# A change to a kernel

A Trainium2 kernel in Tile. Each change is traced through the code before it is run; then its result is given, and at the end why.

## The inputs

From the reference program:

~~~python
D_MODEL = 2048
BATCH = 1
SEQ = 256
DEPTH = 1
CHUNK = 64
Q_BLOCK = 128
EPS = 1e-6
DN_HEADS = 8
DN_DK = 128
DN_DV = 128
CONV_K = 4
FOX_HEADS = 8
FOX_DH = 128
DN_QK = DN_HEADS * DN_DK
DN_V = DN_HEADS * DN_DV
FOX_W = FOX_HEADS * FOX_DH
MIX_WIDTH = DN_V + FOX_W
CONV_CH = 2 * DN_QK + DN_V
IN_SIZES = (DN_QK, DN_QK, DN_V, DN_V, DN_HEADS, DN_HEADS, FOX_W, FOX_W, FOX_W, FOX_HEADS)
IN_WIDTH = 2 * DN_QK + 2 * DN_V + 2 * DN_HEADS + 3 * FOX_W + FOX_HEADS
N_GROUPS = 4
EXPERTS_PER_GROUP = 8
TOP_K = 2
D_EXPERT = 512
kernel_name = 'hybrid_deltanet_fox_hmoe_block'
_drawn_inputs = setup_inputs
def setup_inputs(seed: int = 0) -> dict:
    key = jax.random.key(seed)
    ks = jax.random.split(key, 24)
    f32 = jnp.float32
    L, D = DEPTH, D_MODEL
    nrm = lambda k_, shape, fan: jax.random.normal(k_, shape, f32) * (fan ** -0.5)
    dt = jax.random.uniform(ks[8], (L, DN_HEADS), f32, 0.001, 0.1)
    return {
        'x': jax.random.normal(ks[0], (BATCH, SEQ, D), f32),
        'c': jax.random.normal(ks[1], (BATCH, D), f32),
        'w_ada': nrm(ks[2], (L, D, 6 * D), D),
        'b_ada': 0.01 * jax.random.normal(ks[3], (L, 6 * D), f32),
        'norm1_g': 1.0 + 0.01 * jax.random.normal(ks[4], (L, D), f32),
        'w_in': nrm(ks[5], (L, D, IN_WIDTH), D),
        'conv_w': nrm(ks[6], (L, CONV_K, CONV_CH), CONV_K),
        'a_log': jnp.log(jax.random.uniform(ks[7], (L, DN_HEADS), f32, 1.0, 16.0)),
        'dt_bias': dt + jnp.log(-jnp.expm1(-dt)),
        'dn_onorm_g': 1.0 + 0.01 * jax.random.normal(ks[9], (L, DN_DV), f32),
        'fox_f_bias': jax.random.uniform(ks[10], (L, FOX_HEADS), f32, 1.0, 3.0),
        'w_out': nrm(ks[11], (L, MIX_WIDTH, D), MIX_WIDTH),
        'norm2_g': 1.0 + 0.01 * jax.random.normal(ks[12], (L, D), f32),
        'w_router_group': nrm(ks[13], (L, D, N_GROUPS), D),
        'b_router_group': 0.01 * jax.random.normal(ks[14], (L, N_GROUPS), f32),
        'w_router_expert': nrm(ks[15], (L, D, N_GROUPS * EXPERTS_PER_GROUP), D),
        'b_router_expert': 0.01 * jax.random.normal(ks[16], (L, N_GROUPS * EXPERTS_PER_GROUP), f32),
        'w1': nrm(ks[17], (L, N_GROUPS, EXPERTS_PER_GROUP, D, D_EXPERT), D),
        'w3': nrm(ks[18], (L, N_GROUPS, EXPERTS_PER_GROUP, D, D_EXPERT), D),
        'w2': nrm(ks[19], (L, N_GROUPS, EXPERTS_PER_GROUP, D_EXPERT, D), D_EXPERT),
        'final_g': 1.0 + 0.01 * jax.random.normal(ks[20], (D,), f32),
    }
def setup_inputs(seed=0):
    import zlib
    import numpy as np
    out = dict(_drawn_inputs(seed))
    spreads = {}
    factors = {'norm1_g': 3.947,
     'dn_onorm_g': 2.68,
     'norm2_g': 3.351,
     'b_router_group': 32.671,
     'b_router_expert': 3.198,
     'final_g': 32.804}
    for name, (base, spread) in spreads.items():
        noise = np.random.default_rng([zlib.crc32(name.encode()), seed]).standard_normal(out[name].shape)
        drawn = base * np.exp(spread * noise) if base else spread * noise
        out[name] = __import__('jax').numpy.asarray(drawn.astype(out[name].dtype))
    for name, factor in factors.items():
        out[name] = (out[name] * factor).astype(out[name].dtype)
    return out
~~~

## The kernel

This version passes the check below. Parts that the changes do not touch are left out, as marked.

~~~python
from contextlib import ExitStack
import concourse.bass as bass
import concourse.tile as tile
from concourse import mybir
from concourse._compat import with_exitstack
F32 = mybir.dt.float32
FR = mybir.dt.float32r
BF = mybir.dt.bfloat16
I32 = mybir.dt.int32
AF = mybir.ActivationFunctionType
OP = mybir.AluOpType
AX = mybir.AxisListType
PSUM = bass.MemoryType.PSUM
P = 128
D = 2048
T = 256
NJ = D // P
IN_W = 7192
ADA_W = 6 * D
NE = 32
DE = 512
EPS = 1e-6
BIG = 1.0e30
SLOTS = 64
RB = 6
RC = 5
WB = 5
LW1 = 2
MP = (2, 2, 1, 1, 1, 1, 0)
ARB = 3
ALAG = 1
AB = 4
R1 = 4
PRI = 400
AE = 2
AA = 1
LP = (0,)
NF = 2
AY = 4
AHEAD = 2
ADA_GAP = -8
C_STEP = 2.8
C_HEAD = 0.27
NS = 10
KQ = 4
MAN = 0
MAN1 = 1
YO = 4
YR = 3
C_INIT = 0.0
ORDER = (0, 1, 2, 3, 4, 5, 6)
JORD = (0, 1, 2, 3)
DB = 4
SY = 1
YD = 4
CB = 2
HP = 1
AC = (1024, 128)
OVP = 8
SA = 1
YF = 3
OY = 4
CAP = SLOTS
O_QA, O_KA, O_VA, O_ZA, O_AB, O_QB, O_KB, O_VB, O_F = 0, 1024, 2048, 3072, 4096, 4112, 5136, 6160, 7184
C_ID, C_STR, C_IO, C_STK, C_TRI, C_NEG, C_FOX, C_LEV = 0, 128, 256, 320, 352, 480, 608, 992
C_LATE, C_W = 320, 992 + 4 * 128
def shape_constants():
# ... lines 68 to 84 left out
    k[:, C_IO:C_IO + 64] = c
    return k
V_C, V_N1, V_CW, V_SH, V_SC, V_W = 0, 16, 32, 128, 144, 160
S_DT, S_AL, S_FB, S_RG, S_RE, S_DN, S_W = 0, 8, 16, 24, 28, 60, 188
@with_exitstack
def block_kernel(ctx: ExitStack, tc: tile.TileContext, x, w_ada, w_in, w_out, w_router, w1, w3, w2,
                 vecs, rows, small, consts, out, dbg=None):
    nc = tc.nc
    dbg = dbg or {}
    def dump(name, ap):
        if name in dbg:
            nc.gpsimd.dma_start(dbg[name], ap)
    cp = ctx.enter_context(tc.tile_pool(name="cp", bufs=1))
    V = cp.tile([P, V_W], F32, name="V")
    SM = cp.tile([P, S_W], F32, name="SM")
    KC = cp.tile([P, C_LATE], F32, name="KC")
    MOD = cp.tile([P, 3, 512], F32, name="MOD")
# ... lines 102 to 105 left out
    ones = cp.tile([P, P], F32, name="ones")
    nc.vector.memset(ones, 1.0)
    nhalf = cp.tile([P, 16], F32, name="nhalf")
    nc.gpsimd.memset(nhalf, -0.5)
    phalf = cp.tile([P, 16], F32, name="phalf")
    nc.gpsimd.memset(phalf, 0.5)
    nc.gpsimd.memset(MOD, 0.0)
    hst = ExitStack()
    hpool = hst.enter_context(tc.tile_pool(name="hpool", bufs=1, side="right"))
    wst = ExitStack()
    fst = ExitStack()
    fm = fst.enter_context(tc.tile_pool(name="fm", bufs=1))
    fr = fst.enter_context(tc.tile_pool(name="fr", bufs=1))
    fw = fst.enter_context(tc.tile_pool(name="fw", bufs=1))
    ps_acc = wst.enter_context(tc.tile_pool(name="ps_acc", bufs=4, space=PSUM))
    ps_ada = wst.enter_context(tc.tile_pool(name="ps_ada", bufs=1, space=PSUM))
    front = ExitStack()
    ps_s = front.enter_context(tc.tile_pool(name="ps_s", bufs=3, space=PSUM))
    kp = front.enter_context(tc.tile_pool(name="kp", bufs=1))
    pst1 = ExitStack()
    p1 = pst1.enter_context(tc.tile_pool(name="p1", bufs=1))
    def slot(name, dt=F32):
        return fm.tile([P, 1024], dt, name=name, tag="s4", bufs=NS)
    K = kp.tile([P, C_W - C_LATE], F32, name="K")
    def kc(c0, n):
        return K[:, c0 - C_LATE:c0 - C_LATE + n]
    triu = kc(C_TRI, P)
    xq = [[slot("xq") for u in range(2)] for t in range(2)]
# ... lines 134 to 136 left out
    nc.scalar.dma_start(K, consts[:, C_LATE:])
    nc.scalar.dma_start(SM, small.partition_broadcast(P))
    nc.gpsimd.dma_start(MOD[0:P:32], rows[:, 0:3])
    S2 = cp.tile([P, NJ], F32, name="S2")
    sc_t = cp.tile([P, NJ], F32, name="sc_t")
# ... lines 142 to 144 left out
    cbc = p1.tile([P, NJ, 32], F32, name="cbc")
    nc.vector.tensor_copy(cbc, sc_t[:, :, None].to_broadcast([P, NJ, 32]))
    def rsq(dst, ss, scale, n, e=nhalf):
        nc.gpsimd.tensor_scalar(dst, ss, scale, EPS, op0=OP.mult, op1=OP.add)
        nc.gpsimd.tensor_tensor(dst, dst, e[:, :n], op=OP.pow)
    dummy = fw.tile([P, 1024], F32, name="dummy", tag="wL", bufs=3)
    ssx = cp.tile([P, 2], F32, name="ssx")
    ssp = cp.tile([P, 2, 2], F32, name="ssp")
    for t in range(2):
        for u in range(2):
            nc.scalar.activation(dummy, xq[t][u], AF.Square, accum_out=ssp[:, t, u:u + 1])
    nc.vector.tensor_reduce(ssx, ssp, axis=AX.X, op=OP.add)
    rx = cp.tile([P, 2], F32, name="rx")
# ... lines 158 to 162 left out
    def x_transpose(j):
        pt = ps_s.tile([P, T], F32, name="pt", tag="s")
        for t in range(2):
            nc.tensor.transpose(pt[:, t * P:(t + 1) * P], xq[t][j // 8][:, j % 8 * P:(j % 8 + 1) * P], ident)
        nc.scalar.activation(xT[j // 4][:, j % 4], pt, AF.Copy)
    w_ada_r = w_ada.rearrange("(j p) c -> p j c", p=P)
    def ada_load(g, n, q):
        wt = p1.tile([P, 4, 512], F32, name="mt", tag="mt", bufs=R1)
        c0 = g * D + n * 512
        nc.sync.dma_start(wt, w_ada_r[:, 4 * q:4 * q + 4, c0:c0 + 512])
        return wt
    M1 = cp.tile([P, 2, NJ], F32, name="M1")
    hH = hpool.tile([P, NJ, T], FR, name="hH")
    hL = hpool.tile([P, NJ, T], FR, name="hL")
    def ada_dve(wt, acc, q):
        for i in range(4):
            j = 4 * q + i
            if j == 0:
                nc.vector.tensor_scalar(acc, wt[:, i], sc_t[:, j:j + 1], None, op0=OP.mult)
            else:
                nc.vector.scalar_tensor_tensor(acc, wt[:, i], sc_t[:, j:j + 1], acc, op0=OP.mult, op1=OP.add)
    def mod_T(n):
        ps = ps_ada.tile([P, 512], F32, name="ada", tag="ada")
        mrow = p1.tile([P, 512], F32, name="mrow", tag="mrow", bufs=2)
        arow = p1.tile([P, 512], F32, name="arow", tag="arow", bufs=2)
# ... lines 188 to 200 left out
    def mod_fin(n):
        src = rows_1[n]
        pt = ps_s.tile([P, 2, 4], F32, name="ptm", tag="s")
        for k, row, sel in ((1, src[0], kc(C_STK, 1)), (0, src[1], ones[:, 0:1])):
            for b in range(4):
                nc.tensor.matmul(pt[:, k, b:b + 1], row[:, b * P:(b + 1) * P], sel, start=True, stop=True)
# ... lines 207 to 211 left out
        for j in range(4 * n, 4 * n + 4):
            hf = p1.tile([P, T], F32, name="hf", tag="hf", bufs=3)
# ... lines 214 to 221 left out
    def ada_get():
        g, j, u = ada_todo.pop(0)
        wt = fp.tile([P, 1024], F32, name="at", tag="at", bufs=ARB)
        clock[1] += 1.455
        nc.sync.dma_start(wt, w_ada[j * P:(j + 1) * P, g * D + u * 1024:g * D + (u + 1) * 1024])
        ada_got.append((g, j, u, wt))
    def ada_use():
        g, j, u, wt = ada_got.pop(0)
        if j == 0 and u == 0:
            aacc[g] = fp.tile([P, 2048], F32, name="aacc", tag="aacc", bufs=1)
# ... lines 232 to 247 left out
        if j == NJ - 1 and u == 1:
            lazy.append(ada_sum(g, aacc[g]))
    def ada_some(k):
        for _ in range(k):
            if ada_todo:
                ada_get()
            if len(ada_got) > ALAG or (ada_got and not ada_todo):
                ada_use()
    def ada_sum(g, acc):
        for _ in range(AY):
            yield 1
        ps = ps_ada.tile([P, 512], F32, name="ada2", tag="ada")
        for i in range(4):
            nc.tensor.matmul(ps[32 * i:32 * i + 32], ones[:, 0:32], acc[:, i * 512:(i + 1) * 512],
                             start=True, stop=True, tile_position=(0, 32 * i))
        m = MOD[:, mod_col[g]]
        nc.vector.tensor_tensor(m, ps, m, op=OP.add)
        if g == 3:
            nc.gpsimd.dma_start(S2, m[0:P:32].rearrange("i (q j) -> i q j", j=NJ))
            nc.gpsimd.dma_start(m[0:P:32], rows[:, 3])
        done.add(("ada", g))
    w_in_r = w_in.rearrange("(j p) c -> p j c", p=P)
# ... lines 270 to 272 left out
    def pump():
        if urgent and next(urgent[0], None) is None:
            urgent.pop(0)
        while len(active) < NF:
            ready = [h for h in heads if all(k in done for k in h[0])]
            if not ready:
                break
            heads.remove(ready[0])
            active.append(ready[0][1])
        for _ in range(min(HP, len(active))):
            g = active.pop(0)
            r = next(g, None)
            if r is not None:
                active.append(g)
                clock[0] += r
        for g in list(lazy):
            if next(g, None) is None:
                lazy.remove(g)
    def drain_urgent():
        while urgent:
            pump()
    def wait_for(*keys):
        while not all(k in done for k in keys):
            yield 0
# ... lines 297 to 306 left out
    def w_load():
        src, c0, j0 = w_todo.pop(0)
        raw = fr.tile([P, 2, 512], F32, name="wr", tag="wr", bufs=WB)
        clock[1] += 1.455
        nc.sync.dma_start(raw, src[:, j0:j0 + 2, c0:c0 + 512])
        w_raw.append((j0, raw))
    def w_next():
        while len(w_ready) <= AHEAD and (w_raw or w_todo):
# ... lines 315 to 317 left out
            H = fw.tile([P, 2, 512], FR, name="wH", tag="wH", bufs=AHEAD + 1)
            L = fw.tile([P, 2, 512], FR, name="wL", tag="wL", bufs=AHEAD + 1)
# ... lines 320 to 324 left out
            w_count[0] += 1
            w_ready.append((j0, H, L))
        return w_ready.pop(0)
    def acc_pair(pool, tag):
        return [pool.tile([P, 512], F32, name="acc", tag=tag) for _ in range(2)]
    def halves(a, form):
        if form == "B":
            return a
        a = [u.rearrange("p (b t) -> p b t", b=2) for u in a]
        return [a[b // 2][:, b % 2] for b in range(4)]
    def step(acc, form, lh, ll, first, last, before=None):
        acc = halves(acc, form)
        for _ in range(2):
# ... lines 338 to 353 left out
    def ada_n():
        while ada_todo and clock[1] + 2.9 * ADA_GAP < clock[0]:
            g, j, u = ada_todo[0]
            if j == 0 and u == 0 and g != 2 and ("ada", ada_prev[g]) not in done:
                if ada_got:
                    ada_use()
                return
            ada_some(1)
    ada_prev = {4: 2, 3: 4, 5: 3}
    def ada_finish(g):
        while ("ada", g) not in done:
            if ada_todo and ada_todo[0][0] == g or ada_got and ada_got[0][0] == g:
                ada_some(1)
            pump()
    hHb = [hH[:, 4 * b:4 * b + 4] for b in range(4)]
    hLb = [hL[:, 4 * b:4 * b + 4] for b in range(4)]
    def proj(form, lh=None, ll=None, before=None):
        acc = acc_pair(ps_acc, "acc")
        for q in range(4):
            step(acc, form, lh or hHb, ll or hLb, 0, NJ - 1, before)
            ada_n()
        drain_urgent()
        return halves(acc, form)
    wab = p1.tile([P, NJ, 32], F32, name="wab")
    nc.gpsimd.memset(wab, 0.0)
    order = ExitStack()
    order.enter_context(tc.manual_schedule(engines={mybir.EngineType.PE}))
    acc_k = acc_pair(ps_acc, "acc")
    rot = [acc_pair(ps_acc, "acc"), acc_pair(ps_s, "s")]
    spill = {}
    def spilled(name, c, b, acc):
        form = "T" if c < 3 else "B"
        step(acc, form, hHb, hLb, 4 * b, 4 * b + 3)
        if b == 0:
            spill[name] = slot("spill")
        for u in range(2):
            sl = spill[name][:, u * 512:(u + 1) * 512]
            if b == 0:
                nc.scalar.activation(sl, acc[u], AF.Copy)
            else:
                nc.vector.tensor_tensor(sl, sl, acc[u], op=OP.add)
    early = ("k", "q", "v", "z0", "z1", "vb0", "vb1")
    for _ in mod_T(0):
# ... lines 397 to 401 left out
    for b in range(3):
# ... lines 403 to 414 left out
        if b == 1:
            nc.gpsimd.dma_start(wab[:, :, 0:16], w_in_r[:, :, O_AB:O_AB + 16])
            nc.gpsimd.dma_start(wab[:, :, 16:24], w_in_r[:, :, O_F:O_F + 8])
    order.close()
    b_now[0] = 3
    gp = ps_s.tile([P, T], F32, name="gp", tag="s")
# ... lines 421 to 425 left out
    gs = kp.tile([P, T], F32, name="gs")
    nc.scalar.activation(gs, gp, AF.Copy)
    pst1.close()
    fp = front.enter_context(tc.tile_pool(name="fp", bufs=1, reuse_waits="tile"))
    mixH, mixL = [None] * 4, [None] * 4
    def mix(i):
        for m in (mixH, mixL):
            if m[i // 4] is None:
                m[i // 4] = slot("mix", FR).rearrange("p (h t) -> p h t", h=4)
        return mixH[i // 4][:, i % 4], mixL[i // 4][:, i % 4]
    dnh = fp.tile([P, P], F32, name="dnh")
    beta = fp.tile([P, 2, 8], F32, name="beta")
    gl = fp.tile([P, 2, 32], F32, name="gl")
    lf = fp.tile([P, 2, 32], F32, name="lf")
    ngc = fp.tile([P, 2, 8], F32, name="ngc")
    gx = fp.tile([P, 8], F32, name="gx")
    grow = fp.tile([32, 2, T], F32, name="grow")
    s_count = [0]
    def s_tile(shape, name):
        s_count[0] += 1
        if s_count[0] % 4 == 0 and SA:
            return ps_ada.tile(shape, F32, name=name, tag="ada")
        return ps_s.tile(shape, F32, name=name, tag="s")
    def gates():
# ... lines 450 to 454 left out
        G = fp.tile([P, 2, 32], F32, name="G")
        nc.vector.tensor_copy(G, gq)
        W = fp.tile([P, 2, 16], F32, name="W")
# ... lines 458 to 462 left out
        E1 = fp.tile([P, 2, 16], F32, name="E1")
        E2 = fp.tile([P, 2, 16], F32, name="E2")
        E3 = fp.tile([P, 2, 16], F32, name="E3")
        al = fp.tile([P, 8], F32, name="al")
        eb = fp.tile([P, 2, 8], F32, name="eb")
# ... lines 468 to 485 left out
        for _ in range(8):
# ... lines 487 to 494 left out
        pr = s_tile([P, 2, T], "pr")
# ... lines 496 to 503 left out
    def head_data(name, w, bufs):
        return fp.tile([P, w, T], F32, name=name, tag=name, bufs=bufs)
    def conv_silu(ps, blk, dst):
        acc = fp.tile([P, T], F32, name="cacc", tag="cacc", bufs=CB)
        cw = V[:, V_CW:V_CW + 96]
        nc.scalar.activation(acc, ps, AF.Copy, scale=cw[:, 72 + blk:73 + blk])
        for s in range(1, 4):
            tap = (3 - s) * 24 + blk
            nc.vector.scalar_tensor_tensor(acc[:, s:], ps[:, :T - s], cw[:, tap:tap + 1], acc[:, s:],
                                           op0=OP.mult, op1=OP.add)
        th = fp.tile([P, T], F32, name="cth", tag="cth", bufs=2)
        nc.scalar.activation(th, acc, AF.Tanh, scale=0.5)
        nc.vector.scalar_tensor_tensor(dst, th, 1.0, acc, op0=OP.add, op1=OP.mult)
    live = {"kq": 0, "dec": 0, "vT": 0}
    def head_tile(got, i, name, shape, bufs):
        if i not in got:
            while live[name] >= bufs:
                yield 0
            live[name] += 1
            got[i] = fp.tile(shape, F32, name=name, tag=name, bufs=bufs)
    kqs, vts = {}, {}
    def kq_tile(i):
        return head_tile(kqs, i, "kq", [P, 2, T], KQ)
    def conv_gen(acc, blk, gr, which, key):
        for h in range(4):
            i = 4 * gr + h
            if which < 2:
                yield from kq_tile(i)
                dst = kqs[i][:, which]
            else:
                yield from head_tile(vts, i, "vT", [P, T], 4)
                dst = vts[i]
            conv_silu(acc[h], blk + h, dst)
            yield 1
        done.add(key)
    gz = {}
    def z_gen(gr):
        for t in range(2):
            g = spill[f"z{gr}"][:, t * 512:(t + 1) * 512].rearrange("p (h d) -> p h d", h=4)
            gz[gr, t] = g
            for u in range(2):
                zs = g[:, 2 * u:2 * u + 2]
                th = fp.tile([P, 2, P], F32, name="zth", tag="cth", bufs=2)
                nc.scalar.activation(th, zs, AF.Tanh, scale=0.5)
                nc.vector.scalar_tensor_tensor(th, th, 1.0, zs, op0=OP.add, op1=OP.mult)
                nc.gpsimd.tensor_tensor(zs, th, dnh[:, None, :].to_broadcast([P, 2, P]), op=OP.mult)
                yield 1
        done.add(("z", gr))
    def dn_group(gr):
        ss = fp.tile([P, 4, 2, 2], F32, name="ss", tag="ss", bufs=2)
        vs = fp.tile([P, 4, 2], F32, name="vs", tag="vs", bufs=2)
        br2 = fp.tile([P, 4, 2], F32, name="br2", tag="br2", bufs=2)
        sqs = fp.tile([P, 4, 2], F32, name="sqs", tag="sqs", bufs=2)
        sq2 = fp.tile([P, 4, 2], F32, name="sq2", tag="sq2", bufs=2)
        def norms():
            yield from wait_for("gates", ("kq", gr, 0), ("kq", gr, 1))
            for h in range(4):
# ... lines 561 to 564 left out
                sq = fp.tile([P, P], F32, name="sq", tag="sq", bufs=1)
                for w in range(2):
                    for t in range(2):
                        nc.scalar.activation(sq, pt[:, w, t], AF.Square, accum_out=ss[:, h, w, t:t + 1])
                yield 1
            nc.gpsimd.tensor_scalar(ss, ss, 1.0, 4.0 * EPS, op0=OP.mult, op1=OP.add)
            rr = fp.tile([P, 4, 2, 2], F32, name="rr", tag="rr", bufs=2)
# ... lines 572 to 581 left out
            done.add(("norm", gr))
        urgent.append(norms())
        lazy.append(dn_pre(gr, br2))
        for h in range(4):
            heads.append(([("inv", gr), ("kq", gr, 2)], dn_head(gr, gr * 4 + h, vs[:, h], sqs[:, h], sq2[:, h], h)))
    dcs, inv = {}, {}
    def dec_tile(i):
        yield from head_tile(dcs, i, "dec", [P, 6, P], DB)
    def blk(i):
        return kc(C_LEV + i * P, P)[:, None, :].to_broadcast([P, 2, P])
    def dn_pre(gr, br2s):
        yield from wait_for("gates", ("norm", gr))
        A = fp.tile([64, 16, 16], F32, name="A16", tag="A16", bufs=1)
        X = fp.tile([64, 16, 16], F32, name="X16", tag="X16", bufs=1)
        for h in range(4):
# ... lines 597 to 624 left out
            md = fp.tile([P, 2, P], F32, name="md", tag="on", bufs=2)
            nc.gpsimd.tensor_tensor(md, dec[:, 0:5:4], blk(0), op=OP.mult)
            yield 1
            mc = fp.tile([P, 2, 16], F32, name="mc16", tag="mc16", bufs=2)
# ... lines 629 to 635 left out
        for _ in range(YD):
            yield 1
        for i in range(14, -1, -1):
            n = 15 - i
            tm = fp.tile([64, 15, 15], F32, name="tm16", tag="cth", bufs=2)
# ... lines 641 to 645 left out
        sc = fp.tile([P, 4, 2, 16], F32, name="sc16", tag="sc16", bufs=1)
# ... lines 647 to 650 left out
        for _ in range(YD):
# ... lines 652 to 654 left out
    def dn_head(gr, hd, vs, sqs, sq2, hx):
        vT, AM = vts[hd], dcs[hd]
        S = fp.tile([P, 2, P], F32, name="S", tag="S", bufs=NF)
# ... lines 658 to 664 left out
        Mt = fp.tile([P, 2, P], F32, name="Mt", tag="Mt", bufs=NF)
# ... lines 666 to 670 left out
        vr = fp.tile([P, 2, P], F32, name="vr", tag="vr", bufs=NF)
        for t in range(2):
            nc.scalar.activation(vr[:, t], psv[:, t], AF.Copy, scale=vs[:, t:t + 1])
        for lv in range(1, 4):
# ... lines 675 to 679 left out
            Y = fp.tile([P, 4, P], F32, name="Y", tag="Y", bufs=NF)
# ... lines 681 to 687 left out
        w = fp.tile([P, 2, P], F32, name="w", tag="w", bufs=NF)
# ... lines 689 to 704 left out
        so = fp.tile([P, 2], F32, name="so", tag="so", bufs=3)
        sq = fp.tile([P, P], F32, name="sqo", tag="sq", bufs=1)
        for t in range(2):
            nc.scalar.activation(sq, pso[:, t], AF.Square, accum_out=so[:, t:t + 1])
        yield from wait_for(("z", gr))
        on = fp.tile([P, 2, P], F32, name="on", tag="on", bufs=2)
# ... lines 711 to 716 left out
        for _ in range(YO):
# ... lines 718 to 720 left out
        for _ in range(YO):
# ... lines 722 to 731 left out
    def fox_evac(acc, gr, which):
        for h in range(4):
            i = 8 + 4 * gr + h
            yield from kq_tile(i)
            nc.scalar.activation(kqs[i][:, which], acc[h], AF.Copy, scale=float(P) ** -0.5 if which else 1.0)
            yield 1
        done.add(("fqk", gr, which))
    def fox_head(gr, hd):
# ... lines 740 to 751 left out
        mx = fp.tile([P, 2], F32, name="mx", tag="mx", bufs=2)
        nc.vector.tensor_reduce(mx[:, 0:1], lg[:, 0:P], axis=AX.X, op=OP.max, negate=True)
        nc.vector.tensor_reduce(mx[:, 1:2], lg[:, P:], axis=AX.X, op=OP.max, negate=True)
        sm = fp.tile([P, 2], F32, name="sm", tag="sm", bufs=2)
        nc.scalar.activation(lg[:, 0:P], lg[:, 0:P], AF.Exp, bias=mx[:, 0:1], accum_out=sm[:, 0:1])
        nc.scalar.activation(lg[:, P:], lg[:, P:], AF.Exp, bias=mx[:, 1:2], accum_out=sm[:, 1:2])
        nc.vector.reciprocal(sm, sm)
        nc.vector.tensor_scalar(lg[:, 0:P], lg[:, 0:P], sm[:, 0:1], None, op0=OP.mult)
        nc.vector.tensor_scalar(lg[:, P:], lg[:, P:], sm[:, 1:2], None, op0=OP.mult)
        for _ in range(YF):
# ... lines 762 to 778 left out
    clock[:] = [0.0, C_INIT]
    lazy.append(gates())
    for c in range(7):
        if c == 0:
            step(acc_k, "T", hHb, hLb, 0, NJ - 1)
            urgent.append(conv_gen(halves(acc_k, "T"), blk0[0], 0, 0, ("kq", 0, 0)))
        else:
            spilled(early[c], c, 3, rot[c - 1] if c < 3 else acc_pair(ps_acc, "acc"))
            if c < 3:
                urgent.append(conv_gen(halves([spill[early[c]][:, u * 512:(u + 1) * 512] for u in range(2)], "T"),
                                       blk0[c], 0, c, ("kq", 0, c)))
            if c == 2:
                dn_group(0)
            if c in (3, 4):
                lazy.append(z_gen(c - 3))
        ada_n()
    for c in ORDER:
        acc = proj("T")
        if c < 3:
            urgent.append(conv_gen(acc, blk0[c] + 4, 1, c, ("kq", 1, c)))
            if c == 1:
                dn_group(1)
        else:
            gr, which = (c - 3) // 2, 1 - (c - 3) % 2
            urgent.append(fox_evac(acc, gr, which))
            if which == 0:
                for h in range(4):
                    heads.append(([("fqk", gr, 0), ("fqk", gr, 1)], fox_head(gr, gr * 4 + h)))
    dump("MOD", MOD)
    hst.close()
    xp = ctx.enter_context(tc.tile_pool(name="xp", bufs=1, side="right", reuse_waits="tile"))
    X2 = xp.tile([P, 2, D], F32, name="X2")
    for t in range(2):
        nc.scalar.dma_start(X2[:, t], x[t * P:(t + 1) * P])
    comb = xp.tile([P, 2, NE], F32, name="comb")
    posm = xp.tile([P, 2, NE], F32, name="posm")
    cof = xp.tile([P, 2, NE], F32, name="cof")
    cnt = xp.tile([P, 1], I32, name="cnt")
    def flush(j0):
        if j0 % 4 == 0:
            while not all(("hd", i) in done for i in range(j0, j0 + 4)):
                pump()
    acc = proj("B", mixH, mixL, flush)
    for g in (2, 4, 3, 5):
        ada_finish(g)
    front.close()
    hq = ctx.enter_context(tc.tile_pool(name="hq", bufs=1, side="right", reuse_waits="tile"))
    h2p = hq.tile([P, 2, NJ, P], F32, name="h2p")
    ring2 = ctx.enter_context(tc.tile_pool(name="ring2", bufs=RB, side="right", reuse_waits="tile"))
    lst = ExitStack()
    wp = lst.enter_context(tc.tile_pool(name="wp", bufs=1, side="right", reuse_waits="tile"))
    ps_w = lst.enter_context(tc.tile_pool(name="ps_w", bufs=1, space=PSUM, reuse_waits="tile"))
    RW = wp.tile([P, 512], F32, name="RW")
    nc.gpsimd.memset(RW, 0.0)
    nc.scalar.dma_start(RW[0:P:32], rows[:, 4])
    WR = wp.tile([P, NJ, 36], F32, name="WR")
    nc.scalar.dma_start(WR, w_router[:, 0])
    WP = slot("WP")[:, 0:NJ * 36].rearrange("p (j e) -> p j e", j=NJ)
    nc.scalar.dma_start(WP, w_router[:, 1])
    nc.vector.scalar_tensor_tensor(MOD[:, 1], MOD[:, 1], 1.0, RW, op0=OP.add, op1=OP.mult)
    def bcast(src, n, pool, tag, bufs):
        b = pool.tile([P, 512], F32, name="bc", tag=tag, bufs=bufs)
        nc.gpsimd.partition_broadcast(b, src[32 * n:32 * n + 1])
        return b
    sp = wp.tile([P, 2, 4], F32, name="sp")
    rs = wp.tile([P, T], F32, name="rs")
    nc.gpsimd.memset(rs, 0.0)
    stk = wp.tile([P, 36], F32, name="stk")
    nc.vector.tensor_tensor(stk, ident[:, 0:36], ident[:, 64:100], op=OP.add)
    pre = ps_w.tile([P, T], F32, name="pre", tag="pre")
    def mix_out(n, acc, g1b, G2b):
        xg = [wp.tile([P, 512], F32, name="xg", tag="xg", bufs=2) for _ in range(2)]
        for t in range(2):
            xs = X2[:, t, n * 512:(n + 1) * 512]
            tmp = wp.tile([P, 512], F32, name="tmp", tag="tmp", bufs=2)
            nc.vector.tensor_tensor(tmp, acc[t], g1b, op=OP.mult)
            nc.vector.tensor_tensor(xs, xs, tmp, op=OP.add)
            sq5 = wp.tile([P, 512], F32, name="sq5", tag="sq5", bufs=1)
            nc.scalar.activation(sq5, xs, AF.Square, accum_out=sp[:, t, n:n + 1])
            nc.gpsimd.tensor_tensor(xg[t], xs, G2b, op=OP.mult)
            nc.scalar.activation(h2p[:, t, :, 32 * n:32 * n + 32].rearrange("p j q -> p q j"),
                                 xg[t].rearrange("p (q j) -> p q j", j=NJ), AF.Copy)
        for _ in range(OY):
            yield 1
        for k2 in range(2):
            pt = ps_w.tile([P, 2, T], F32, name="ptr", tag="w", bufs=2)
            for t in range(2):
                for a in range(2):
                    k = 2 * k2 + a
                    nc.tensor.transpose(pt[:, a, t * P:(t + 1) * P], xg[t][:, k * P:(k + 1) * P], ident)
            xt = wp.tile([P, 2, T], F32, name="xt", tag="xt", bufs=2)
            nc.scalar.activation(xt, pt, AF.Copy)
            yield 1
            for a in range(2):
                m = 4 * n + 2 * k2 + a
                nc.tensor.matmul(pre[64 * a:64 * a + 36], WR[:, m], xt[:, a], start=m < 2, stop=m >= NJ - 2,
                                 tile_position=(0, 64 * a))
            yield 1
    for n in range(4):
        g1b = bcast(MOD[:, 0], n, wp, "g1b", 2)
        G2b = bcast(MOD[:, 1], n, wp, "G2b", 2)
        if n:
            acc = proj("B", mixH, mixL)
        urgent.append(mix_out(n, acc, g1b, G2b))
        if n == 1:
            pc = ps_w.tile([P, 2, 64], F32, name="pc", tag="w", bufs=2)
            for j in range(NJ):
                nc.tensor.matmul(pc[0:1, 0, 0:36], S2[:, j:j + 1], WP[:, j], start=j == 0, stop=j == NJ - 1)
            cr = wp.tile([1, 36], F32, name="cr")
            nc.scalar.activation(cr, pc[0:1, 0, 0:36], AF.Copy)
            nc.tensor.matmul(pc[:, 1, 0:36], ones[0:1], cr, start=True, stop=True)
            con = wp.tile([P, 36], F32, name="con")
            nc.vector.tensor_tensor(con, pc[:, 1, 0:36], SM[:, S_RG:S_RG + 36], op=OP.add)
    while lazy or urgent:
        pump()
    fst.close()
    est = ExitStack()
    gp2 = ctx.enter_context(tc.tile_pool(name="gp2", bufs=1, reuse_waits="tile"))
    ep = est.enter_context(tc.tile_pool(name="ep", bufs=1, reuse_waits="tile"))
    r2 = xp.tile([P, 2], F32, name="r2")
    nc.vector.tensor_reduce(r2, sp, axis=AX.X, op=OP.add)
    rsq(r2, r2, 1.0 / D, 2)
    R = wp.tile([P, 2, 36], F32, name="R")
    nc.scalar.activation(rs[0:36], pre[0:36], AF.Copy)
    nc.vector.tensor_copy(rs[64:100], pre[64:100])
    rq = ps_w.tile([P, 2, 36], F32, name="rq", tag="w", bufs=2)
# ... lines 905 to 911 left out
    def col(name, n=1, dt=F32):
        return ep.tile([P, 2, n], dt, name=name)
    def first_max(v, n, name):
        mx = col("mx" + name)
        nc.vector.tensor_reduce(mx, v, axis=AX.X, op=OP.max)
        c = col("c" + name, n)
        nc.vector.tensor_tensor(c, v, mx.to_broadcast([P, 2, n]), op=OP.is_ge)
        nc.vector.scalar_tensor_tensor(c, c, -100.0, KC[:, None, C_IO:C_IO + n].to_broadcast([P, 2, n]),
                                       op0=OP.mult, op1=OP.add)
        mi = col("mi" + name)
        nc.vector.tensor_reduce(mi, c, axis=AX.X, op=OP.min)
        nc.vector.tensor_tensor(c, c, mi.to_broadcast([P, 2, n]), op=OP.is_equal)
        return mx, c
    GLv = R[:, :, 0:4]
    mxg, ohg = first_max(GLv, 4, "g")
# ... lines 927 to 931 left out
    el4 = ep.tile([P, 2, 4, 8], F32, name="el4")
# ... lines 933 to 949 left out
    sel = ep.tile([P, 2, 4, 8], F32, name="sel")
    nc.vector.tensor_tensor(sel, ohb, sel8[:, :, None, :].to_broadcast([P, 2, 4, 8]), op=OP.mult)
    pk = ps_w.tile([P, 3, NE], F32, name="pk", tag="w", bufs=2)
# ... lines 953 to 961 left out
    nc.vector.tensor_tensor(comb.rearrange("p t (g e) -> p t g e", g=4), ohb,
                            oh1[:, :, None, :].to_broadcast([P, 2, 4, 8]), op=OP.mult)
    okm = col("okm", NE)
    nc.vector.tensor_scalar(okm, pk[:, 0:2], float(CAP), None, op0=OP.is_lt)
    nc.vector.tensor_tensor(cof, comb, okm, op=OP.mult)
# ... lines 967 to 970 left out
    mc = ep.tile([P, 1], F32, name="mc")
# ... lines 972 to 974 left out
    dump("posm", posm)
    lst.close()
    wst.close()
    zp = ctx.enter_context(tc.tile_pool(name="zp", bufs=1, side="right", reuse_waits="tile"))
    sf = zp.tile([P, 2, 4], F32, name="sf")
    FG = zp.tile([P, 512], F32, name="FG")
    nc.scalar.dma_start(FG[0:P:32], rows[:, 5])
    fgb = [bcast(FG, n, zp, "fgb", 4) for n in range(4)]
    g2b = []
    for n in range(4):
        g2b.append(bcast(MOD[:, 2], n, gp2, "g2b", 4))
    ps_h = est.enter_context(tc.tile_pool(name="ps_h", bufs=2, space=PSUM, reuse_waits="tile"))
    ps_o = est.enter_context(tc.tile_pool(name="ps_o", bufs=4, space=PSUM, reuse_waits="tile"))
    ps_g = est.enter_context(tc.tile_pool(name="ps_g", bufs=2, space=PSUM, reuse_waits="tile"))
    ring_n = [0]
    def ring2_tile():
        ring_n[0] += 1
        if ring_n[0] % (RB + RC) >= RB:
            return ep.tile([P, 2048], F32, name="r3t", tag="r3t", bufs=RC)
        return ring2.tile([P, 2048], F32, name="r2t", tag="r2t")
    w1_r = w1.rearrange("e (p j) f -> e p j f", j=NJ)
# ... lines 996 to 998 left out
    def overflow():
        most = nc.values_load(cnt[0:1, 0:1], min_val=0, max_val=T)
        with tc.If(most > CAP):
            dr = ep.tile([P, 2, P], F32, name="dr", tag="ow", bufs=2)
            for t in range(2):
                nc.vector.tensor_scalar(dr[:, t], ident, r2[:, t:t + 1], None, op0=OP.mult)
            hv = [ep.tile([P, 8, T], F32, name="hv", tag="heT", bufs=2) for _ in range(2)]
            for j in range(0, NJ, 2):
                pt = ps_g.tile([P, 2, T], F32, name="pth", tag="g")
# ... lines 1008 to 1012 left out
            with tc.For_i(0, NE, 1) as e:
                hp = [[ps_o.tile([P, 512], F32, name="hx", tag="o") for t in range(2)] for m in range(2)]
                for m, wr in enumerate((w1_r, w3_r)):
                    for q in range(4):
                        tl = ring2.tile([P, 2048], F32, name="r2t", tag="r2t").rearrange("p (j f) -> p j f", j=4)
# ... lines 1018 to 1023 left out
                hT = ep.tile([P, 4, T], F32, name="vhT", tag="ob", bufs=1)
                for t in range(2):
                    th = ep.tile([P, 512], F32, name="vth", tag="eth", bufs=2)
# ... lines 1027 to 1030 left out
                    pt = ps_g.tile([P, 4, P], F32, name="vpt", tag="g")
# ... lines 1032 to 1035 left out
                for c in range(4):
                    tl = ring2.tile([P, 2048], F32, name="r2t", tag="r2t").rearrange("p (o d) -> p o d", o=1)
                    nc.sync.dma_start(tl, w2_r[bass.ds(e, 1), :, c].rearrange("o p d -> p o d"))
                    wt.append(tl)
                for n in range(4):
                    for t in range(2):
                        py = ps_g.tile([P, 512], F32, name="vpy", tag="g")
# ... lines 1043 to 1045 left out
                        vy = ep.tile([P, 512], F32, name="vy", tag="eth", bufs=2)
                        nc.vector.tensor_tensor(vy, py, g2b[n], op=OP.mult)
                        xs = X2[:, t, n * 512:(n + 1) * 512]
                        nc.vector.tensor_tensor(xs, xs, vy, op=OP.add)
    for pr in range(NE // 2):
        e0 = 2 * pr
        if pr == OVP:
            overflow()
        oh = ep.tile([P, 2, 2, SLOTS], F32, name="oh", tag="oh", bufs=1)
        nc.vector.tensor_tensor(oh, iota[:, None, None, :].to_broadcast([P, 2, 2, SLOTS]),
                                posm[:, :, e0:e0 + 2, None].to_broadcast([P, 2, 2, SLOTS]), op=OP.is_equal)
        ohw = ep.tile([P, 2, 2, SLOTS], F32, name="ohw", tag="ohw", bufs=2)
        nc.vector.tensor_tensor(ohw, oh, comb[:, :, e0:e0 + 2, None].to_broadcast([P, 2, 2, SLOTS]), op=OP.mult)
        heT = ep.tile([P, NJ, P], F32, name="heT", tag="heT", bufs=2)
        ohr = ep.tile([P, 2, 2, SLOTS], F32, name="ohr", tag="ohr", bufs=2)
        nc.vector.tensor_tensor(ohr.rearrange("p t a s -> p t (a s)"), oh.rearrange("p t a s -> p t (a s)"),
                                r2[:, :, None].to_broadcast([P, 2, 2 * SLOTS]), op=OP.mult)
        for j4 in range(4):
            pg_ = ps_g.tile([P, 4, P], F32, name="pgt", tag="g")
            for jj in range(4):
                for t in range(2):
                    nc.tensor.matmul(pg_[:, jj], h2p[:, t, 4 * j4 + jj], ohr[:, t], start=t == 0, stop=t == 1)
            nc.vector.tensor_tensor(heT[:, 4 * j4:4 * j4 + 4], pg_,
                                    S2[:, 4 * j4:4 * j4 + 4, None].to_broadcast([P, 4, P]), op=OP.add)
        h1 = ps_h.tile([P, 512], F32, name="h1", tag="h")
        h3 = ps_h.tile([P, 512], F32, name="h3", tag="h")
        for q in range(4):
            for hx, wr in ((h1, w1_r), (h3, w3_r)):
                wt = []
                for i in range(2):
                    tl = ring2_tile().rearrange("p (j f) -> p j f", j=4)
                    nc.sync.dma_start(tl, wr[e0 + i, :, 4 * q:4 * q + 4])
                    wt.append(tl)
                for jj in range(4):
                    j = 4 * q + jj
                    for i in range(2):
                        nc.tensor.matmul(hx[64 * i:64 * i + 64], heT[:, j, 64 * i:64 * i + 64], wt[i][:, jj],
                                         start=j == 0, stop=j == NJ - 1, tile_position=(0, 64 * i))
        th = ep.tile([P, 512], F32, name="eth", tag="eth", bufs=2)
        nc.scalar.activation(th, h1, AF.Tanh, scale=0.5)
        nc.vector.scalar_tensor_tensor(th, th, 1.0, h1, op0=OP.add, op1=OP.mult)
        nc.vector.scalar_tensor_tensor(th, th, 0.5, h3, op0=OP.mult, op1=OP.mult)
        pt = ps_g.tile([P, 4, P], F32, name="pht", tag="g")
        for c in range(4):
            nc.tensor.transpose(pt[:, c], th[:, c * P:(c + 1) * P], ident)
        hT = ep.tile([P, 4, P], F32, name="hidT", tag="hidT", bufs=2)
        nc.scalar.activation(hT, pt, AF.Copy)
        pw = ps_g.tile([P, 2, P], F32, name="pwt", tag="g")
        for t in range(2):
            nc.tensor.transpose(pw[:, t], ohw[:, t].rearrange("p a b -> p (a b)"), ident)
        ow = ep.tile([P, 2, P], F32, name="ow", tag="ow", bufs=2)
        nc.scalar.activation(ow, pw, AF.Copy)
        po = [ps_o.tile([P, 512], F32, name="po", tag="o") for _ in range(4)]
        ob = ep.tile([P, D], F32, name="ob", tag="ob", bufs=1)
        def scatter(t, n):
            py = ps_g.tile([P, 512], F32, name="py", tag="g")
            nc.tensor.matmul(py, ow[:, t], ob[:, n * 512:(n + 1) * 512], start=True, stop=True)
            xs = X2[:, t, n * 512:(n + 1) * 512]
            nc.vector.tensor_tensor(xs, xs, py, op=OP.add)
            return xs
        def scale_out(n):
            nc.vector.tensor_tensor(ob[:, n * 512:(n + 1) * 512], po[n], g2b[n], op=OP.mult)
        if pr < NE // 2 - 1:
            for c in range(4):
                wt = []
                for i in range(2):
                    tl = ring2_tile()
                    nc.sync.dma_start(tl, w2_r[e0 + i, :, c])
                    wt.append(tl)
                for n in range(4):
                    for i in range(2):
                        nc.tensor.matmul(po[n][64 * i:64 * i + 64], hT[:, c, 64 * i:64 * i + 64],
                                         wt[i][:, n * 512:(n + 1) * 512], start=c == 0, stop=c == 3,
                                         tile_position=(0, 64 * i))
            for n in range(4):
                scale_out(n)
            for t in range(2):
                for n in range(4):
                    scatter(t, n)
        else:
            for n in range(4):
# ... lines 1127 to 1134 left out
                scale_out(n)
                for t in range(2):
                    xs = scatter(t, n)
                    sqf = zp.tile([P, 512], F32, name="sqf", tag="sqf", bufs=2)
                    nc.scalar.activation(sqf, xs, AF.Square, accum_out=sf[:, t, n:n + 1])
                    if n < 3:
                        nc.gpsimd.tensor_tensor(xs, xs, fgb[n], op=OP.mult)
    rf = zp.tile([P, 2], F32, name="rf")
    nc.vector.tensor_reduce(rf, sf, axis=AX.X, op=OP.add)
    rsq(rf, rf, 1.0 / D, 2)
    for t in range(2):
        for n in range(4):
            xs = X2[:, t, n * 512:(n + 1) * 512]
            if n == 3:
                nc.vector.scalar_tensor_tensor(xs, xs, rf[:, t:t + 1], fgb[n], op0=OP.mult, op1=OP.mult)
            elif n % 2:
                nc.vector.tensor_scalar(xs, xs, rf[:, t:t + 1], None, op0=OP.mult)
            else:
                nc.scalar.activation(xs, xs, AF.Copy, scale=rf[:, t:t + 1])
            if n % 2:
                nc.sync.dma_start(out[0, t * P:(t + 1) * P, (n - 1) * 512:(n + 1) * 512],
                                  X2[:, t, (n - 1) * 512:(n + 1) * 512])
    est.close()
_OUTS = [((1, 256, 2048), 'float32')]
def host_layout(inp):
# ... lines 1160 to 1164 left out
    r6 = g['b_ada'].reshape(6, 4, 512)
    rows = np.stack([r6[2], r6[4], r6[3], r6[5], g['norm2_g'].reshape(4, 512), g['final_g'].reshape(4, 512)], axis=1)
    small = np.concatenate([g[n].reshape(-1) for n in ('dt_bias', 'a_log', 'fox_f_bias', 'b_router_group',
                                                       'b_router_expert', 'dn_onorm_g')])
    wr = np.concatenate([g['w_router_group'][0], g['w_router_expert'][0]], axis=1)
    return {
        'x': g['x'][0], 'w_ada': g['w_ada'][0], 'w_in': g['w_in'][0], 'w_out': g['w_out'][0], 'w_router': np.stack([wr.reshape(NJ, P, 36).transpose(1, 0, 2), wr.reshape(P, NJ, 36)], axis=1),
        'w1': g['w1'].reshape(NE, D, DE), 'w3': g['w3'].reshape(NE, D, DE), 'w2': g['w2'].reshape(NE, DE, D),
        'vecs': vecs, 'rows': rows, 'small': small, 'consts': shape_constants(),
    }
def kernel(**inputs):
# ... lines 1176 to 1182 left out
    for name, a in host_layout(inputs).items():
        a = _np.ascontiguousarray(a)
        arrays[f"in_{name}_dram"] = a
        args.append(nc.dram_tensor(f"in_{name}_dram", a.shape, _mybir.dt.from_np(a.dtype), kind="ExternalInput").ap())
    for i, (shape, dtype) in enumerate(_OUTS):
        dt = _mybir.dt.from_np(_np.dtype(dtype))
        args.append(nc.dram_tensor(f"out_{i}_dram", shape, dt, kind="ExternalOutput").ap())
    with _tile.TileContext(nc) as tc:
        block_kernel(tc, *args)
    r = _run(nc, [arrays], core_ids=[0])
    return r.results[0]["out_0_dram"]
~~~

## The check

Each version is built for the chip and then run in the instruction-level simulator with its race detector on. The run must end, and the outputs must be finite and agree with the reference within bounds. A version can fail by a data race, a semaphore race, a deadlock, NaN or inf, wrong values, a read of memory that it has not written, or a refusal by the build. The simulator fills memory that was never written with NaN and refuses most reads of bytes that still belong to an earlier tile. Tile gives a tile its slot at its first write; tiles of one tag take their slots in the order in which the code first writes them, while other ready work may be reordered; a deadlock over slots is found when the kernel is built.

## Change 1, to the kernel above

~~~diff
--- before.py
+++ after.py
@@ -22,8 +22,9 @@
 EPS = 1e-6
 BIG = 1.0e30
 SLOTS = 64
-RB = 6
-RC = 5
+RB = 7
+RC = 7
+GA = 2
 WB = 5
 LW1 = 2
 MP = (2, 2, 1, 1, 1, 1, 0)
@@ -114,9 +115,9 @@
     hpool = hst.enter_context(tc.tile_pool(name="hpool", bufs=1, side="right"))
     wst = ExitStack()
     fst = ExitStack()
-    fm = fst.enter_context(tc.tile_pool(name="fm", bufs=1))
     fr = fst.enter_context(tc.tile_pool(name="fr", bufs=1))
     fw = fst.enter_context(tc.tile_pool(name="fw", bufs=1))
+    fm = fst.enter_context(tc.tile_pool(name="fm", bufs=1))
     ps_acc = wst.enter_context(tc.tile_pool(name="ps_acc", bufs=4, space=PSUM))
     ps_ada = wst.enter_context(tc.tile_pool(name="ps_ada", bufs=1, space=PSUM))
     front = ExitStack()
@@ -828,18 +829,19 @@
     lst = ExitStack()
     wp = lst.enter_context(tc.tile_pool(name="wp", bufs=1, side="right", reuse_waits="tile"))
     ps_w = lst.enter_context(tc.tile_pool(name="ps_w", bufs=1, space=PSUM, reuse_waits="tile"))
-    RW = wp.tile([P, 512], F32, name="RW")
+    wqs = ExitStack()
+    wq = wqs.enter_context(tc.tile_pool(name="wq", bufs=1, reuse_waits="tile"))
+    RW = wq.tile([P, 512], F32, name="RW", tag="tmp", bufs=2)
     nc.gpsimd.memset(RW, 0.0)
     nc.scalar.dma_start(RW[0:P:32], rows[:, 4])
-    WR = wp.tile([P, NJ, 36], F32, name="WR")
+    WR = wq.tile([P, NJ, 36], F32, name="WR")
     nc.scalar.dma_start(WR, w_router[:, 0])
     WP = slot("WP")[:, 0:NJ * 36].rearrange("p (j e) -> p j e", j=NJ)
     nc.scalar.dma_start(WP, w_router[:, 1])
     nc.vector.scalar_tensor_tensor(MOD[:, 1], MOD[:, 1], 1.0, RW, op0=OP.add, op1=OP.mult)
-    def bcast(src, n, pool, tag, bufs):
-        b = pool.tile([P, 512], F32, name="bc", tag=tag, bufs=bufs)
-        nc.gpsimd.partition_broadcast(b, src[32 * n:32 * n + 1])
-        return b
+    def bcast(dst, src, n):
+        nc.gpsimd.partition_broadcast(dst, src[32 * n:32 * n + 1])
+        return dst
     sp = wp.tile([P, 2, 4], F32, name="sp")
     rs = wp.tile([P, T], F32, name="rs")
     nc.gpsimd.memset(rs, 0.0)
@@ -847,14 +849,13 @@
     nc.vector.tensor_tensor(stk, ident[:, 0:36], ident[:, 64:100], op=OP.add)
     pre = ps_w.tile([P, T], F32, name="pre", tag="pre")
     def mix_out(n, acc, g1b, G2b):
-        xg = [wp.tile([P, 512], F32, name="xg", tag="xg", bufs=2) for _ in range(2)]
+        xg = [wq.tile([P, 512], F32, name="xg", tag="xg", bufs=2) for _ in range(2)]
         for t in range(2):
             xs = X2[:, t, n * 512:(n + 1) * 512]
-            tmp = wp.tile([P, 512], F32, name="tmp", tag="tmp", bufs=2)
+            tmp = wq.tile([P, 512], F32, name="tmp", tag="tmp", bufs=2)
             nc.vector.tensor_tensor(tmp, acc[t], g1b, op=OP.mult)
             nc.vector.tensor_tensor(xs, xs, tmp, op=OP.add)
-            sq5 = wp.tile([P, 512], F32, name="sq5", tag="sq5", bufs=1)
-            nc.scalar.activation(sq5, xs, AF.Square, accum_out=sp[:, t, n:n + 1])
+            nc.scalar.activation(tmp, xs, AF.Square, accum_out=sp[:, t, n:n + 1])
             nc.gpsimd.tensor_tensor(xg[t], xs, G2b, op=OP.mult)
             nc.scalar.activation(h2p[:, t, :, 32 * n:32 * n + 32].rearrange("p j q -> p q j"),
                                  xg[t].rearrange("p (q j) -> p q j", j=NJ), AF.Copy)
@@ -866,7 +867,7 @@
                 for a in range(2):
                     k = 2 * k2 + a
                     nc.tensor.transpose(pt[:, a, t * P:(t + 1) * P], xg[t][:, k * P:(k + 1) * P], ident)
-            xt = wp.tile([P, 2, T], F32, name="xt", tag="xt", bufs=2)
+            xt = wq.tile([P, 2, T], F32, name="xt", tag="xt", bufs=2)
             nc.scalar.activation(xt, pt, AF.Copy)
             yield 1
             for a in range(2):
@@ -875,8 +876,8 @@
                                  tile_position=(0, 64 * a))
             yield 1
     for n in range(4):
-        g1b = bcast(MOD[:, 0], n, wp, "g1b", 2)
-        G2b = bcast(MOD[:, 1], n, wp, "G2b", 2)
+        g1b = bcast(wq.tile([P, 512], F32, name="g1b", tag="g1b", bufs=2), MOD[:, 0], n)
+        G2b = bcast(wq.tile([P, 512], F32, name="G2b", tag="G2b", bufs=2), MOD[:, 1], n)
         if n:
             acc = proj("B", mixH, mixL)
         urgent.append(mix_out(n, acc, g1b, G2b))
@@ -889,11 +890,12 @@
             nc.tensor.matmul(pc[:, 1, 0:36], ones[0:1], cr, start=True, stop=True)
             con = wp.tile([P, 36], F32, name="con")
             nc.vector.tensor_tensor(con, pc[:, 1, 0:36], SM[:, S_RG:S_RG + 36], op=OP.add)
+    nc.scalar.dma_start(MOD[0:P:32, 1], rows[:, 5])
     while lazy or urgent:
         pump()
+    wqs.close()
     fst.close()
     est = ExitStack()
-    gp2 = ctx.enter_context(tc.tile_pool(name="gp2", bufs=1, reuse_waits="tile"))
     ep = est.enter_context(tc.tile_pool(name="ep", bufs=1, reuse_waits="tile"))
     r2 = xp.tile([P, 2], F32, name="r2")
     nc.vector.tensor_reduce(r2, sp, axis=AX.X, op=OP.add)
@@ -975,21 +977,20 @@
     dump("posm", posm)
     lst.close()
     wst.close()
-    zp = ctx.enter_context(tc.tile_pool(name="zp", bufs=1, side="right", reuse_waits="tile"))
-    sf = zp.tile([P, 2, 4], F32, name="sf")
-    FG = zp.tile([P, 512], F32, name="FG")
-    nc.scalar.dma_start(FG[0:P:32], rows[:, 5])
-    fgb = [bcast(FG, n, zp, "fgb", 4) for n in range(4)]
-    g2b = []
-    for n in range(4):
-        g2b.append(bcast(MOD[:, 2], n, gp2, "g2b", 4))
+    sf = xp.tile([P, 2, 4], F32, name="sf")
     ps_h = est.enter_context(tc.tile_pool(name="ps_h", bufs=2, space=PSUM, reuse_waits="tile"))
     ps_o = est.enter_context(tc.tile_pool(name="ps_o", bufs=4, space=PSUM, reuse_waits="tile"))
     ps_g = est.enter_context(tc.tile_pool(name="ps_g", bufs=2, space=PSUM, reuse_waits="tile"))
     ring_n = [0]
     def ring2_tile():
+        n = ring_n[0]
         ring_n[0] += 1
-        if ring_n[0] % (RB + RC) >= RB:
+        if RB + RC <= n < RB + RC + 3:
+            tag, bufs = (("heT", 2), ("ob", 1), ("g2b", 1))[n - RB - RC]
+            return ep.tile([P, 2048], F32, name="r4t", tag=tag, bufs=bufs)
+        if n >= RB + RC:
+            n -= 3
+        if n % (RB + RC) >= RB:
             return ep.tile([P, 2048], F32, name="r3t", tag="r3t", bufs=RC)
         return ring2.tile([P, 2048], F32, name="r2t", tag="r2t")
     w1_r = w1.rearrange("e (p j) f -> e p j f", j=NJ)
@@ -1060,7 +1061,7 @@
         ohr = ep.tile([P, 2, 2, SLOTS], F32, name="ohr", tag="ohr", bufs=2)
         nc.vector.tensor_tensor(ohr.rearrange("p t a s -> p t (a s)"), oh.rearrange("p t a s -> p t (a s)"),
                                 r2[:, :, None].to_broadcast([P, 2, 2 * SLOTS]), op=OP.mult)
-        for j4 in range(4):
+        def gather(j4):
             pg_ = ps_g.tile([P, 4, P], F32, name="pgt", tag="g")
             for jj in range(4):
                 for t in range(2):
@@ -1069,7 +1070,11 @@
                                     S2[:, 4 * j4:4 * j4 + 4, None].to_broadcast([P, 4, P]), op=OP.add)
         h1 = ps_h.tile([P, 512], F32, name="h1", tag="h")
         h3 = ps_h.tile([P, 512], F32, name="h3", tag="h")
+        for j4 in range(GA):
+            gather(j4)
         for q in range(4):
+            if q + GA < 4:
+                gather(q + GA)
             for hx, wr in ((h1, w1_r), (h3, w3_r)):
                 wt = []
                 for i in range(2):
@@ -1081,6 +1086,12 @@
                     for i in range(2):
                         nc.tensor.matmul(hx[64 * i:64 * i + 64], heT[:, j, 64 * i:64 * i + 64], wt[i][:, jj],
                                          start=j == 0, stop=j == NJ - 1, tile_position=(0, 64 * i))
+        if pr == 0:
+            g2t = ep.tile([P, 2048], F32, name="g2b", tag="g2b", bufs=1)
+            g2b = [bcast(g2t[:, n * 512:(n + 1) * 512], MOD[:, 2], n) for n in range(4)]
+        if pr == NE // 2 - 1:
+            fgt = ep.tile([P, 2048], F32, name="fgb", tag="heT", bufs=2)
+            fgb = [bcast(fgt[:, n * 512:(n + 1) * 512], MOD[:, 1], n) for n in range(4)]
         th = ep.tile([P, 512], F32, name="eth", tag="eth", bufs=2)
         nc.scalar.activation(th, h1, AF.Tanh, scale=0.5)
         nc.vector.scalar_tensor_tensor(th, th, 1.0, h1, op0=OP.add, op1=OP.mult)
@@ -1135,11 +1146,11 @@
                 scale_out(n)
                 for t in range(2):
                     xs = scatter(t, n)
-                    sqf = zp.tile([P, 512], F32, name="sqf", tag="sqf", bufs=2)
+                    sqf = ep.tile([P, 512], F32, name="sqf", tag="eth", bufs=2)
                     nc.scalar.activation(sqf, xs, AF.Square, accum_out=sf[:, t, n:n + 1])
                     if n < 3:
                         nc.gpsimd.tensor_tensor(xs, xs, fgb[n], op=OP.mult)
-    rf = zp.tile([P, 2], F32, name="rf")
+    rf = xp.tile([P, 2], F32, name="rf")
     nc.vector.tensor_reduce(rf, sf, axis=AX.X, op=OP.add)
     rsq(rf, rf, 1.0 / D, 2)
     for t in range(2):
~~~

### Trace

1. The hunks, in order.
   - Constants: RB 6→7, RC 5→7, new GA = 2.
   - Pool order on the left side becomes fr, fw, fm.
   - New left pool wq takes RW (tag tmp), WR, xg, tmp, xt, g1b and G2b from wp. The tag sq5 is gone and Square writes into tmp.
   - bcast now takes a destination.
   - rows[:, 5] is loaded into MOD column 1 after the mix loop. wqs closes before fst, and gp2 is gone.
   - zp is gone: sf and rf go to xp, g2b and fgb become ep tiles (tags g2b and heT), sqf uses tag eth.
   - ring2_tile counts from 0, and its indices RB+RC to RB+RC+2 borrow the tags heT, ob and g2b.
   - The gather of heT becomes a function interleaved with the w1/w3 loop.

2. Space in the mix phase, in bytes per partition.
   - cp, printed tiles: V 640, SM 752, KC 1280, MOD 6144, ones 512, small ones about 416, so 9744.
   - fr 5×4096 = 20480; fw 6×4096 = 24576; fm 10×4096 = 40960.
   - wq: tmp, xg, xt, g1b and G2b at 4096 each plus WR 2304, so 22784. wp keeps about 1776.
   - ring2 7×8192 = 57344; hq 16384; xp about 17204.
   - The sum is 211252, about 206.3 KiB, against the 208 KiB or so that the Trainium skill's SBUF page gives as usable. It fits by the printed tiles; the unprinted ones cannot be added.

3. Space in the expert phase.
   - ep: r3t 57344, heT 16384, ob 8192, g2b 8192, oh 1024, ohw 2048, ohr 2048, eth 4096, hidT 4096, ow 2048, so 105472, plus roughly 1200 of routing columns.
   - With cp 9744, xp 17204, hq 16384, ring2 57344 and wp 1776 the sum is about 209124.
   - The old version had wp 28656, gp2 8192, ring2 49152 and ep 80896 + 1200 open together, about 211388. The new peak of this phase is lower.

4. Pool stack. Does wq close in order? front.close() precedes it, so wq lies above fm on the left. `wqs.close()` runs just before `fst.close()`, and ep opens afterwards. The nesting holds.

5. Tag tmp, bufs 2. RW is written first, by the memset and the DMA, and last read by the `MOD[:, 1]` scalar_tensor_tensor. tmp of n=0, t=0 takes the other slot; tmp of t=1 takes RW's slot, whose last reader depends on nothing in mix_out. Square writes tmp after `nc.vector.tensor_tensor(xs, xs, tmp, op=OP.add)` has read it, and its own input xs depends on that add. No cycle and no stale data here.

6. MOD column 1. Is it still needed when rows[:, 5] lands? Its printed readers are the four G2b broadcasts, all traced before `nc.scalar.dma_start(MOD[0:P:32, 1], rows[:, 5])`; Tile orders the write behind them. Shapes are [4, 512] on both sides. The broadcasts at the last pair read rows 0, 32, 64 and 96, which are exactly those written. final_g is index 5 of rows, so the data is right. mod_col is not printed, but `rows[:, 3]` goes to the column of g=3, and the removed code read g2b from column 2 too.

7. The gather. With GA = 2, gather(0) and gather(1) precede q=0; q=0 issues gather(2), q=1 issues gather(3), q=2 and 3 issue none. Step q reads heT[:, 4q..4q+3], and gather(q) is before it in every case: q=2 uses what q=0 issued, q=3 what q=1 issued. The accumulation groups in h1/h3 are in ps_h and pg_ is in ps_g; two live tiles never share a bank, so `start=t == 0` in pg_ leaves the bits of h1 and h3 alone.

8. ring2_tile, by hand, RB+RC = 14.
   - Pair 0, w1/w3: q=0 takes n=0..3, q=1 takes 4..7, q=2 takes 8..11, q=3 takes 12..15.
   - n=0..6 are ring2, n=7..13 are r3t.
   - n=14 (h3, q=3, i=0) uses tag heT; n=15 (h3, q=3, i=1) uses tag ob.
   - n=16 is the next call. The w1/w3 loop makes 4×2×2 = 16 calls, indices 0 to 15, so n=16 is the w2 load with c=0, i=0, and its tag is g2b with bufs=1.
   - overflow() calls `ring2.tile` directly in its printed lines and comes at pr == 8, so it does not shift this count.

9. Tag heT: heT of pair 0 in one slot, r4t n=14 in the other, heT of pair 1 takes a slot once pair 0's matmuls have released it. Tag ob: r4t n=15 is first written before ob of pair 0, and its readers are the h3 matmuls of jj 0..3, which do not need ob. Both borrowings close.

10. Tag g2b: which tile is first written first? In pair 0, after the q loop, the code does `g2t = ep.tile([P, 2048], F32, name="g2b", tag="g2b", bufs=1)` and at once writes it with four bcast calls. Only later, in `for c in range(4)`, does ring2_tile return the r4t of n=16 with the same tag, first written by `nc.sync.dma_start(tl, w2_r[e0 + i, :, c])`. Tiles of one tag are first written in code order, so g2t takes the single slot and r4t must wait for its release.

11. When is g2t released? Its readers are `scale_out`, `nc.vector.tensor_tensor(ob[...], po[n], g2b[n], op=OP.mult)`, in all of pairs 0 to 15, and the vy product in overflow. The first of them, in pair 0, reads po[n]. po[n] is complete only after the matmuls of c=0..3, and the c=0, i=0 matmul reads `wt[0]`, which is the r4t waiting for the slot. So: DMA into r4t waits for release of g2t; release waits for scale_out of pair 0 (and of all later pairs); scale_out waits for the matmul; the matmul waits for the DMA. This is a closed cycle.

12. Can reordering break it? The order of first writes within the tag is fixed, and data dependences fix the rest. Could n=16 fall earlier? Lines 996 to 998 are left out, just after ring2_tile and w1_r; the printed uses call for w3_r and w2_r there, and nothing printed calls ring2_tile before pair 0. With n=16 in the w1/w3 loop the slot would be free before g2t; the printed count puts it one call past.

13. Remaining places. fgt in pair 15 takes tag heT with bufs 2: heT of pair 14 is finished by then, and fgt stays live to the end with no later heT. sqf in tag eth takes slots after th. The last-pair lines 1127 to 1134 are left out. sf in xp is written in all eight columns before the reduction. None of these comes before pair 0's w2 load.

14. Weighing: the space sums fit, though with under 2 KiB of printed slack in the mix phase. The cycle over the single g2b slot holds on every schedule and is expected to be met while the kernel is built, during slot allocation for pair 0. The forecast is a deadlock.

Verdict before the run: it deadlocks (chance of passing: 4 in 100).

### Result

The version deadlocked.

~~~text
DeadlockException: Deadlock detected!
Tile r4t_6788 (needed by I-6789, InstDMACopy from kernel.py::1124) is waiting for a slot of tag 'g2b' of pool 'ep' (bufs=1); all of that tag's slots are held by g2b_6762.
Tile oh_7590 (needed by I-7591, InstTensorTensor from kernel.py::1056) is waiting for a slot of tag 'oh' (without tag= or offset=, a tile's tag is its name) of pool 'ep' (bufs=1); all of that tag's slots are held by oh_7348.
Tile ohw_7350 (needed by I-7351, InstTensorTensor from kernel.py::1059) is waiting for a slot of tag 'ohw' (without tag= or offset=, a tile's tag is its name) of pool 'ep' (bufs=2); all of that tag's slots are held by ohw_6866, ohw_7108.
Tile ohr_7353 (needed by I-7354, InstTensorTensor from kernel.py::1062) is waiting for a slot of tag 'ohr' (without tag= or offset=, a tile's tag is its name) of pool 'ep' (bufs=2); all of that tag's slots are held by ohr_6869, ohr_7111.
Tile r2t_6951 (needed by I-6952, InstDMACopy from kernel.py::1082) is waiting for a slot of tag 'r2t' (without tag= or offset=, a tile's tag is its name) of pool 'ring2' (bufs=7); all of that tag's slots are held by r2t_6790, r2t_6800, r2t_6802, r2t_6812, r2t_6814, r2t_6824, r2t_6826.
Tile r3t_6997 (needed by I-6998, InstDMACopy from kernel.py::1082) is waiting for a slot of tag 'r3t' (without tag= or offset=, a tile's tag is its name) of pool 'ep' (bufs=7); all of that tag's slots are held by r3t_6903, r3t_6905, r3t_6915, r3t_6917, r3t_6937, r3t_6939, r3t_6949.
If the tiles on a line above must be live at the same time, raise bufs= for their tag or give some of them another tag.
  line 1201, in kernel: with _tile.TileContext(nc) as tc:
~~~

## Trying a fix

Steps 8, 10 and 11 found this. r4t_6788, written at line 1124, is call n=16, the first w2 load; it waits for the single g2b slot held by g2b_6762, which is g2t. The borrowed range `RB + RC <= n < RB + RC + 3` runs one call past the w1/w3 loop.

~~~diff
--- before.py
+++ after.py
@@ -986,6 +986,6 @@
         n = ring_n[0]
         ring_n[0] += 1
-        if RB + RC <= n < RB + RC + 3:
-            tag, bufs = (("heT", 2), ("ob", 1), ("g2b", 1))[n - RB - RC]
+        if RB + RC - 1 <= n < RB + RC + 2:
+            tag, bufs = (("heT", 2), ("ob", 1), ("g2b", 1))[n - RB - RC + 1]
             return ep.tile([P, 2048], F32, name="r4t", tag=tag, bufs=bufs)
         if n >= RB + RC:
~~~

Calls 13, 14 and 15 now borrow heT, ob and g2b, all inside pair 0's w1/w3 loop. g2t then waits only for h3 matmuls that need nothing of it. Call 16 maps to 13 and takes the seventh, unused r3t slot; call 17 maps to ring index 0 as before. No space is added. The risk is a hidden fault in later pairs, the last pair's left-out lines or the moved mix tiles; passing is likely. Chance of passing: 86 in 100.

The patched version passed the check.

The run confirms that g2t and the borrowed tile no longer block each other; the patched version was not run on a chip. The patch cures the fault and keeps all three loans, so pair 0's first 17 loads still find unused slots. It gives up one overlap: the g2t broadcasts now wait for the last h3 matmuls of pair 0's first expert loop. No second place needs mending. The seventh r3t slot is as forecast by the count, which the run does not show separately.

## Why change 1 failed

The rule that decides comes from the stated check: a slot is given at first write, and tiles of one tag are first written in code order. With one slot, a tile whose release depends on a later tile of the same tag can never be released.

Before the change `g2b` had its own four slots in pool `gp2`, and `ring2_tile` borrowed from no other tag, so no weight load could wait for the slot of a `g2b` tile.

On a chip. The build stops while the instructions are being ordered, so no program exists and nothing reaches a chip.

The trace in hindsight. The forecast was right; steps 8, 10 and 11 decided it and hold. One slip: step 6 says of MOD column 1 "Its printed readers are the four G2b broadcasts", but the in-place `nc.vector.scalar_tensor_tensor(MOD[:, 1], MOD[:, 1], 1.0, RW, ...)` reads it as well, and so does `nc.vector.tensor_tensor(m, ps, m, op=OP.add)` in `ada_sum` for whichever g `mod_col` sends to column 1 (`dump("MOD", MOD)` emits nothing here, since `dbg` is empty). These reads stand before the new load, so the step's result holds. The passing run of the patched version settles the doubts about space, the `heT` and `ob` loans and column 1 for the check. Steps 6 and 13 touched left-out lines without resting the verdict on them. The count of steps 8 and 12 does assume that the left-out lines 996 to 998 never call `ring2_tile`; the message bears it out, since it puts the waiting `r4t` tile at the w2 load.

To carry over. When a ring borrows a slot of another tag, count its calls to find which load gets it, and check that the tile whose slot it must wait for does not need that load's result before its own release.
